# A change to a kernel

A Trainium2 kernel in Tile. Each change is traced through the code before it is run; then its result is given, and at the end why.

## The inputs

From the reference program:

~~~python
D_MODEL = 1024
BATCH = 1
SEQ = 256
DEPTH = 2
CHUNK = 64
Q_BLOCK = 128
HEAD_DIM = 64
FOX_HEADS = 8
FOX_DIM = FOX_HEADS * HEAD_DIM
GLA_HEADS = 4
GLA_DK = 64
GLA_DV = 128
GLA_QK = GLA_HEADS * GLA_DK
GLA_V = GLA_HEADS * GLA_DV
GLA_RANK = 16
GLA_TAU = 16.0
MIX_WIDTH = FOX_DIM + GLA_V
IN_COLS = 3 * FOX_DIM + FOX_HEADS + 2 * GLA_QK + 2 * GLA_V + GLA_RANK
S5_GROUP = 16
S5_GROUPS = D_MODEL // S5_GROUP
S5_STATE = 64
D_FF = 2816
N_EXPERTS = 8
TOP_K = 2
EXPERT_FF = 2816
N_EVEN = (DEPTH + 1) // 2
N_ODD = DEPTH // 2
EPS = 1e-6
kernel_name = "fox_gla_s5_moe_adaln_hybrid"
~~~

The reference program's inputs, by name, type and shape:

~~~text
x: float32 [1, 256, 1024]
c: float32 [1, 1024]
e_norm_mix: float32 [1, 1024]
e_mod_mix_w: float32 [1, 1024, 3072]
e_mod_mix_b: float32 [1, 3072]
e_w_in: float32 [1, 1024, 3096]
e_fox_fb: float32 [1, 8]
e_gla_w2: float32 [1, 16, 256]
e_gla_b2: float32 [1, 256]
e_gla_norm: float32 [1, 128]
e_w_o: float32 [1, 1024, 1024]
e_norm_ffn: float32 [1, 1024]
e_mod_ffn_w: float32 [1, 1024, 3072]
e_mod_ffn_b: float32 [1, 3072]
e_ffn_gate: float32 [1, 1024, 2816]
e_ffn_up: float32 [1, 1024, 2816]
e_ffn_down: float32 [1, 2816, 1024]
o_norm_mix: float32 [1, 1024]
o_mod_mix_w: float32 [1, 1024, 3072]
o_mod_mix_b: float32 [1, 3072]
o_w_in: float32 [1, 1024, 1024]
o_lam_re: float32 [1, 64, 64]
o_lam_im: float32 [1, 64, 64]
o_log_dt: float32 [1, 64]
o_b_re: float32 [1, 64, 64, 16]
o_b_im: float32 [1, 64, 64, 16]
o_c_re: float32 [1, 64, 16, 64]
o_c_im: float32 [1, 64, 16, 64]
o_d_skip: float32 [1, 1024]
o_w_glu: float32 [1, 1024, 1024]
o_w_o: float32 [1, 1024, 1024]
o_norm_ffn: float32 [1, 1024]
o_mod_ffn_w: float32 [1, 1024, 3072]
o_mod_ffn_b: float32 [1, 3072]
o_router: float32 [1, 1024, 8]
o_exp_gate: float32 [1, 8, 1024, 2816]
o_exp_up: float32 [1, 8, 1024, 2816]
o_exp_down: float32 [1, 8, 2816, 1024]
final_norm: float32 [1024]
~~~

## The kernel

This version passes the check below. Parts that the changes do not touch are left out, as marked.

~~~python
import math
from contextlib import ExitStack
import numpy as np
import concourse.bass as bass
import concourse.tile as tile
from concourse import mybir
F32 = mybir.dt.float32
F32R = mybir.dt.float32r
I32 = mybir.dt.int32
AF = mybir.ActivationFunctionType
OP = mybir.AluOpType
AX = mybir.AxisListType
D = 1024
# ... lines 14 to 16 left out
NE = 8
# ... lines 18 to 94 left out
class Stream:
# ... lines 96 to 100 left out
        self.raw, self.hl = {}, {}
        self.waiting = self.split = 0
# ... lines 103 to 111 left out
        slot = self.free.pop(0)
        if slot[1] is None:
            return slot[0], slot
        return slot[0].tile([128, self.width], F32, name=name, tag=slot[1], bufs=max(slot[2], 1)), slot
# ... lines 116 to 134 left out
    def prep_next(self, later=False):
# ... lines 136 to 138 left out
        raw, slot = self.raw.pop(i)
# ... lines 140 to 155 left out
        def rest():
            if kind not in MODS:
                nc.vector.tensor_tensor(out=lo, in0=raw, in1=hi.bitcast(F32), op=OP.subtract)
            if slot[2]:
                self.free.append(slot)
            self.fill()
# ... lines 162 to 187 left out
class Trunk:
# ... lines 189 to 204 left out
        for fn in self.sched.pop(self.u, []):
# ... lines 206 to 210 left out
    def ps(self, shape=None):
        self.npsum += 1
        return self.psum.tile(shape or [128, 512], F32, name=f"ps{self.npsum}", tag="ps", bufs=self.nps)
# ... lines 214 to 218 left out
    def mod_unit(self, key, raw):
        m, sec, k = key
        nc = self.nc
        raw = raw.rearrange("p a n -> p (a n)")
# ... lines 223 to 276 left out
    def gate_diag(self, m):
# ... lines 278 to 285 left out
    def gate_mm(self):
# ... lines 287 to 292 left out
    def gate_out(self, tag="gate"):
# ... lines 294 to 430 left out
    def mixer(self):
        nc, at = self.nc, self.at
# ... lines 433 to 436 left out
        u0 = self.u
        on = lambda u, fn: self.on(u0 + u, fn)
# ... lines 439 to 497 left out
        for par, part, u in ((0, 0, 15), (1, 0, 16), (0, 1, 16), (1, 1, 17), (0, 2, 17), (1, 2, 18)):
# ... lines 499 to 522 left out
        nc, at = self.nc, self.at
# ... lines 524 to 531 left out
    def gate_act(self, i):
        nc, at = self.nc, self.at
# ... lines 534 to 538 left out
        nc.scalar.activation(x, x, AF.Exp, scale=-1.0)
        nc.scalar.activation(x, x, AF.Ln, bias=self.ones[:, 0:1])
    def gate_sum(self):
        nc, at = self.nc, self.at
# ... lines 543 to 546 left out
        v.tensor_tensor(out=self.fm, in0=self.fm, in1=self.fa, op=OP.subtract)
        self.dump("bl", self.bl)
    def forget(self):
        nc, at, cs = self.nc, self.at, self.cst
# ... lines 551 to 561 left out
    def level(self, l):
        nc, at, bl = self.nc, self.at, self.bl
# ... lines 564 to 568 left out
        E, B = v(e), v(bl)
        sub = lambda o, x, y: nc.vector.tensor_tensor(out=o, in0=x, in1=y, op=OP.subtract)
        if l <= 64:
            mid = B[:, :, 0, l - 1:l].to_broadcast([128, 256 // l, l])
            sub(E[:, :, 0, :], mid, B[:, :, 0, :])
            if l < 64:
                sub(E[:, :, 1, :], B[:, :, 1, :], mid)
            else:
                nc.vector.tensor_copy(E[:, :, 1, :], B[:, :, 1, :])
# ... lines 578 to 594 left out
    def gla_scores(self, par, part):
        nc, at = self.nc, self.at
        zz = {l: z.rearrange("p (b s) -> p b s", b=2) for l, z in self.zz.items()}
        mm = lambda o, x, y: nc.tensor.matmul(o, x, y, start=True, stop=True)
        if (par, part) == (0, 0):
# ... lines 600 to 603 left out
        P = slice(64 * par, 64 * par + 64)
        bk = self.gb[par, part] = self.ps()
        if part == 0:
            v1 = bk[:, 0:256].rearrange("p (b c) -> p b c", b=2)
            v2 = bk[:, 256:512].rearrange("p (b t c) -> p b t c", b=2, t=2)
            for b in range(2):
                mm(v1[:, b, :], zz[128][P, b, 0:128], zz[128][P, b, 128:256])
                for t in range(2):
                    o = 128 * t
                    mm(v2[0:64, b, t, :], zz[64][P, b, o:o + 64], zz[64][P, b, o + 64:o + 128])
            return
        if part == 1:
            v3 = bk[:, 0:128].rearrange("p (b t c) -> p b t c", b=2, t=2)
            for b in range(2):
                for i in range(4):
                    o = 64 * i
                    q = o % 128
                    mm(v3[q:q + 32, b, i // 2, :], zz[32][P, b, o:o + 32], zz[32][P, b, o + 32:o + 64])
        for j in range(3 * part - 3, 3 * part):
# ... lines 623 to 625 left out
            w = bk[:, c:c + 128].rearrange("p (b t c) -> p b t c", b=2, t=2)
            for b in range(2):
                for t in range(2):
                    for i in range(4):
                        o = 128 * t + 32 * i
                        mm(w[32 * i:32 * i + 32, b, t, :], x[P, b, o:o + 32], y[P, b, o:o + 32])
    def gla_mask(self, par, part):
        nc, at = self.nc, self.at
        bk = self.gb.pop((par, part))
        AT = self.AT.rearrange("p (b r) t c -> p r b t c", r=2)
        if part == 0:
            AXv = self.AX.rearrange("p (b r) c -> p r b c", r=2)
            nc.scalar.copy(AXv[:, par], bk[:, 0:256].rearrange("p (b c) -> p b c", b=2))
            v2 = bk[:, 256:512].rearrange("p (b t c) -> p b t c", b=2, t=2)
            for b in range(2):
                nc.scalar.copy(AT[0:64, par, b, :, 64:128], v2[0:64, b])
            return
        if part == 1:
            v3 = bk[:, 0:128].rearrange("p (b t c) -> p b t c", b=2, t=2)
            for b in range(2):
                for q in (0, 64):
                    nc.scalar.copy(AT[q:q + 32, par, b, :, q + 32:q + 64], v3[q:q + 32, b])
            self.gdl[par] = at.tile([128, 4, 32, 6], F32, name="dl", tag="dl", bufs=2)
        dl = self.gdl[par]
        for j in range(3 * part - 3, 3 * part):
            c = 128 + 128 * (j % 3)
            nc.vector.tensor_tensor(out=dl[:, :, :, j], in0=bk[:, c:c + 128].rearrange("p (n c) -> p n c", c=32),
                                    in1=self.lvl[:, j, :].unsqueeze(1).to_broadcast([128, 4, 32]), op=OP.mult)
        if part == 2:
            self.gds[par] = at.tile([128, 4, 32], F32, name="ds", tag="ds", bufs=2)
            nc.vector.tensor_reduce(out=self.gds[par], in_=dl, axis=AX.X, op=OP.add)
    def gla_place(self, par):
# ... lines 658 to 660 left out
        for i in range(4):
            for b in range(2):
                R = slice(32 * i, 32 * i + 32)
                (nc.scalar.copy if b else nc.vector.tensor_copy)(AT[R, par, b, :, R], dv[R, b])
    def gla_pv(self):
        nc = self.nc
        self.go = [self.ps([128, 4, 128]) for _ in range(2)]
# ... lines 668 to 675 left out
        nc, at = self.nc, self.at
# ... lines 677 to 698 left out
    def gla_T(self):
        nc = self.nc
        self.gt = []
        for h2 in range(2):
            p = self.ps([128, 2, S])
            for j in range(2):
                for t in range(2):
                    nc.tensor.transpose(p[:, j, 128 * t:128 * t + 128], self.sg[:, t, 2 * h2 + j, :], self.ident)
            self.gt.append(p)
    def parts(self, hi, lo, x):
        self.nc.scalar.activation(hi, x, AF.Copy)
        self.nc.vector.tensor_tensor(out=lo, in0=x, in1=hi.bitcast(F32), op=OP.subtract)
# ... lines 711 to 714 left out
    def fox_begin(self):
        kp, at = self.keep, self.at
# ... lines 717 to 725 left out
    def fox_scores(self, par, which):
        nc = self.nc
        P = slice(64 * par, 64 * par + 64)
        for i in which:
            w, hps = (128, range(4)) if i == 0 else (S, range(2 * i - 2, 2 * i))
            rows = slice(0, 128) if i == 0 else slice(128, 256)
            b = self.ps([128, 512 // w, w])
            for j, hp in enumerate(hps):
                nc.tensor.matmul(b[:, j, :], self.fq[P, hp, rows], self.fk[P, hp, 0:w], start=True, stop=False)
                nc.tensor.matmul(b[:, j, :], self.Lc[P, hp, rows], self.Rc[P, 0:w], start=False, stop=True)
            self.fb_banks[par, i] = b
    def fox_mask(self, par, which):
        nc = self.nc
        ca = self.cst[:, C_CAUS:C_CAUS + 128]
        for i in which:
            b, w = self.fb_banks.pop((par, i)), self.fox_view(par, i)
            if i:
                nc.scalar.copy(w[:, :, 0:128], b[:, :, 0:128])
# ... lines 744 to 770 left out
    def fox_T(self, hp):
        nc = self.nc
        for q in range(2):
            h = 2 * hp + q
            pt = self.ps()
            nc.tensor.transpose(pt[:, 0:128], self.P0[:, h, :], self.ident)
            nc.tensor.transpose(pt[:, 128:256], self.P1[:, h, 0:128], self.ident)
            nc.tensor.transpose(pt[:, 256:384], self.P1[:, h, 128:256], self.ident)
            self.PT[h] = pt
    def fox_Tout(self, hp):
        nc = self.nc
        for q in range(2):
            h = 2 * hp + q
            t = self.at.tile([128, 384], F32, name="PT", tag="PT", bufs=4)
            (nc.vector.tensor_copy if q else nc.scalar.copy)(t, self.PT[h][:, :384])
            self.PT[h] = t
    def fox_PV(self, hp):
        nc = self.nc
        o = self.ps()
# ... lines 790 to 797 left out
    def ffn(self):
        nc, kp = self.nc, self.keep
        hh, hl = self.h
        down = [[self.ps() for _ in range(2)] for _ in range(2)]
        nb = FF // 256
        hid = {}
        def gate_up(i):
            g = self.ps([128, 2, S])
            self.ws_units(("fg", i), 2, hh, hl, g)
            s = kp.tile([128, 2, S], F32, name="fsil", tag="t2k", bufs=4)
            self.after(G1, lambda: nc.scalar.activation(s, g, AF.Silu))
            u = self.ps([128, 2, S])
            self.ws_units(("fu", i), 2, hh, hl, u)
            h = kp.tile([128, 2, S], F32, name="fh", tag="t2k", bufs=4)
            self.after(G2, lambda: nc.vector.tensor_tensor(out=h, in0=u, in1=s, op=OP.mult))
            hid[i] = h
        def split(i, hi, lo):
# ... lines 815 to 818 left out
            self.after(hi, lambda: nc.scalar.activation(a, h, AF.Copy))
            self.after(lo, lambda: nc.vector.tensor_tensor(out=b, in0=h, in1=a.bitcast(F32), op=OP.subtract))
# ... lines 821 to 833 left out
        for i in range(1, nb):
            if i == nb - 1:
                self.after(1, lambda: self.gate_diag("e_mod_ffn"))
                self.after(3, self.gate_mm)
                self.after(4, self.gate_out)
# ... lines 839 to 844 left out
    def s5_dt(self, x, K):
# ... lines 846 to 865 left out
        v.tensor_tensor(out=n, in0=n, in1=h, op=OP.subtract)
        yield
        for i, y in enumerate((h, n)):
# ... lines 869 to 873 left out
    def s5_tables(self, u0):
        nc, s5, kp, I = self.nc, self.s5, self.keep, self.ins
# ... lines 876 to 878 left out
        on = lambda u, fn: self.on(u0 + u, fn)
# ... lines 880 to 890 left out
        def params():
            tt(x, lr, dtc, OP.mult)
            tt(th, li, dtc, OP.mult)
            a.activation(t1, x, AF.Tanh, scale=0.5)
# ... lines 895 to 904 left out
        def params2():
            a.activation(si, th, AF.Sin)
            a.activation(s2, th, AF.Sin, scale=0.5)
# ... lines 908 to 919 left out
        def params4():
# ... lines 921 to 927 left out
            tt(t1, t1, t2, OP.subtract)
# ... lines 929 to 931 left out
        def c_expand():
            for h in range(2):
                P = slice(64 * h, 64 * h + 64)
                a.copy(st["Cx"][P, 0, :, h, :], bc[P, 2])
                a.activation(st["Cx"][P, 1, :, h, :], bc[P, 3], AF.Copy, scale=-1.0)
        B = lambda z, n=16: z.unsqueeze(2).to_broadcast([128, z.shape[1], n])
        cb = lambda z, sl: B(z[:, sl])
        def cmul(o_r, o_i, x_r, x_i, y_r, y_i, tmp):
            tt(o_r, x_r, y_r, OP.mult, g)
            tt(tmp, x_i, y_i, OP.mult, g)
            tt(o_r, o_r, tmp, OP.subtract, g)
# ... lines 943 to 960 left out
        def hc_out(q, t):
            sl = slice(8 * q, 8 * q + 8)
            for h in range(2):
                P = slice(64 * h, 64 * h + 64)
                Hv = self.H[P].rearrange("p r i (t h k) -> p r i t h k", t=4, h=2)
                a.copy(Hv[:, sl, 0, t, h, :], st["HC"][P, t % 2, 0])
                a.activation(Hv[:, sl, 1, t, h, :], st["HC"][P, t % 2, 1], AF.Copy, scale=-1.0)
        def expand(u):
            for i in range(2):
                for h in range(2):
                    P = slice(64 * h, 64 * h + 64)
                    (v.tensor_copy if h else a.copy)(
                        st["X"][P, i].rearrange("p r t h k -> p (r t) h k")[:, :, h, :],
                        st["GC"][P, i, 4 * u:4 * u + 4].rearrange("p r t k -> p (r t) k"))
        def g_T(i):
            p = st["gT"] = self.ps([128, 4, 128])
            for r in range(4):
                nc.tensor.transpose(p[:, r, :], st["X"][:, i, r].rearrange("p t h k -> p (t h k)"), self.ident)
        def g_out(q, u, i):
            r0 = 8 * q + 4 * u
            (v.tensor_copy if i else a.copy)(self.G[:, r0:r0 + 4, i, :], st["gT"])
        def lag(q, u):
            p = st["lg"] = self.ps()
# ... lines 984 to 989 left out
        def lag_out():
            st["lgs"] = st["tmp"][1]
            a.copy(st["lgs"], st["lg"][:, 0:128])
        def lag_T(u):
            if u == 0:
                st["R"] = self.ps([128, 8, 32])
            nc.tensor.transpose(st["R"].rearrange("p r c -> p (r c)")[:, 128 * u:128 * u + 128], st["lgs"], self.ident)
        def l_out(q):
            sl = slice(8 * q, 8 * q + 8)
            R = st["Rs"]
            a.copy(R, st["R"])
            d = kp.tile([128, 8, 32], F32, name="s5d", tag="t2k", bufs=4)
            tt(d[96:128], self.ident[96:128, 96:128].unsqueeze(1).to_broadcast([32, 8, 32]),
               dsk[96:128, sl].unsqueeze(2).to_broadcast([32, 8, 32]), OP.mult)
            tt(R[96:128], R[96:128], d[96:128], OP.add)
            for t, s0, d0, n in ((3, 0, 0, 128), (2, 32, 0, 32), (2, 64, 32, 32), (2, 96, 64, 32), (1, 64, 0, 64),
                                 (0, 96, 0, 32)):
                (v.tensor_copy if n > 32 else a.copy)(self.L[d0:d0 + n, sl, 32 * t:32 * t + 32], R[s0:s0 + n])
        def e_begin():
            E = self.E = s5.tile([128, 2, 32, 64], F32, name="E", tag="E")
# ... lines 1010 to 1012 left out
            tt(c4[:, 0], c4[:, 0], c4[:, 1], OP.subtract)
# ... lines 1014 to 1016 left out
            tt(c4[:, 2], c4[:, 2], c4[:, 3], OP.subtract)
# ... lines 1018 to 1022 left out
        def e_double(k):
# ... lines 1024 to 1030 left out
            tt(wr, wr, wi, OP.subtract, g)
# ... lines 1032 to 1034 left out
            cmul(E[:, 0, :, k:2 * k], E[:, 1, :, k:2 * k], E[:, 0, :, 0:k], E[:, 1, :, 0:k], B(wr, k), B(wi, k),
# ... lines 1036 to 1038 left out
        for i, fn in enumerate((params, params1, params2, params3, params4)):
            on(10 + i, fn)
# ... lines 1041 to 1076 left out
        for i, k in enumerate((2, 4, 8, 16, 32)):
            on(t0 + 1 + i, lambda k=k: e_double(k))
    def s5_core(self):
        nc, kp = self.nc, self.keep
# ... lines 1081 to 1086 left out
        T = lambda n: kp.tile([128, 8, 64], F32, name=n, tag="t2k", bufs=4)
        def u_out(q, bank):
# ... lines 1089 to 1091 left out
            for j in range(4):
                for t in range(4):
                    a.copy(Uv[32 * t:32 * t + 32, :, j, :], src[32 * j:32 * j + 32, :, :, t])
        def state_in(q):
            st["bu", q] = bu = [self.ps([128, 8, 64]) for _ in range(2)]
# ... lines 1097 to 1109 left out
        def rotate(q):
# ... lines 1111 to 1119 left out
            tt(m3, m3, m4, OP.subtract, g)
        def scan(q):
# ... lines 1122 to 1129 left out
            tt(sr[:, 0, :, 1:64], m1[:, :, 0:63], m3[:, :, 0:63], OP.subtract, g)
# ... lines 1131 to 1133 left out
        def state_out(q):
            y = st["y", q] = self.ps([128, 8, 64])
# ... lines 1136 to 1141 left out
        def gelu(q):
            y = st["y", q]
            k = st["k", q] = kp.tile([128, 8, 64], F32, name="k", tag="hid", bufs=2)
            a.activation(k, y, AF.Square, scale=math.sqrt(0.044715))
            v.scalar_tensor_tensor(out=k, in0=k, scalar=1.0, in1=y, op0=OP.add, op1=OP.mult)
            a.activation(k, k, AF.Tanh, scale=math.sqrt(2.0 / math.pi))
        def gelu2(q):
# ... lines 1149 to 1152 left out
            for j in range(4):
                for t in range(4):
                    o, i = dst[32 * j:32 * j + 32, 2 * q:2 * q + 2, :, t], kv[32 * t:32 * t + 32, :, j, :]
                    if j < YJ[q]:
                        a.activation(o, i, AF.Copy, scale=0.5)
# ... lines 1158 to 1161 left out
        def split(q):
            sl = slice(2 * q, 2 * q + 2)
            self.parts(self.yh[:, sl], self.yl[:, sl], self.yf[:, sl])
        u0 = self.u
        for q in range(4):
            bank = self.ps([128, 2, S])
            self.ws_units(("si", q), 2, hh, hl, bank)
            u_out(q, bank)
            u = u0 + 2 * q + 2
# ... lines 1171 to 1177 left out
        self.yh, self.yl = self.hT_tiles()
        split(0)
        self.gb = [self.ps([128, 2, S]) for _ in range(4)]
        for r in range(4):
            if r == 3:
                yield
            for h in range(2):
                wh, wl = self.st.take(("sg", r, h))
                for q in (2 * h, 2 * h + 1):
                    for f in range(2):
                        c = 256 * (q % 2) + 128 * f
                        for kk in range(2):
                            k = 2 * r + kk
                            self.mm3(self.gb[q][:, f, :], wh[:, kk, c:c + 128], wl[:, kk, c:c + 128],
                                     self.yh[:, k, :], self.yl[:, k, :], start=(k == 0 and f == 0),
# ... lines 1193 to 1197 left out
    def glu(self, q):
        nc, kp = self.nc, self.keep
        if q == 0:
            self.zh = self.ex.tile([128, NCH, S], F32R, name="zh", tag="z", bufs=2)
            self.zl = self.ex.tile([128, NCH, S], F32R, name="zl", tag="z", bufs=2)
        sl = slice(2 * q, 2 * q + 2)
        t = kp.tile([128, 2, S], F32, name="sgt", tag="t2k", bufs=4)
        nc.scalar.activation(t, self.gb[q], AF.Tanh, scale=0.5)
        nc.vector.scalar_tensor_tensor(out=t, in0=t, scalar=1.0, in1=self.yf[:, sl], op0=OP.add, op1=OP.mult)
        nc.scalar.activation(self.zh[:, sl], t, AF.Copy, scale=0.5)
        nc.vector.scalar_tensor_tensor(out=self.zl[:, sl], in0=t, scalar=0.5, in1=self.zh[:, sl].bitcast(F32),
                                       op0=OP.mult, op1=OP.subtract)
    def logits(self):
        nc = self.nc
        A, sh = self.cols["o_mod_ffn", 1], self.cols["o_mod_ffn", 0]
        self.hr = [self.keep.tile([128, NCH, 128], F32, name=f"hr{t}", tag="acc", bufs=2) for t in range(2)]
        def step(t, c2):
            for k in (2 * c2, 2 * c2 + 1):
# ... lines 1216 to 1219 left out
                else:
                    nc.scalar.activation(h, p, AF.Identity, bias=sh[:, k:k + 1], scale=A[:, k:k + 1])
            if (t, c2) == (1, 3):
                self.xn = self.keep.tile([128, 2, D], F32, name="xn", tag="xn", bufs=1)
# ... lines 1224 to 1227 left out
    def warm(self, n):
        if not n:
            return
        p = self.ps()
        for _ in range(n):
            self.nc.tensor.matmul(p[:, 0:128], self.ones, self.ident, start=True, stop=True)
    def route(self):
        nc, kp, ex = self.nc, self.keep, self.ex
# ... lines 1236 to 1241 left out
        for i in range(3):
            lend(ex, 2, "rawi", "hl2", 3)
        self.st.fill()
        lg = self.ps()
# ... lines 1246 to 1253 left out
        self.xTs = ex.tile([128, 2, NCH, 128], F32, name="xTs", tag="z", bufs=2)
        self.st.fill()
        sm = lambda n, w=8: ex.tile([128, 2, w], F32, name=n)
# ... lines 1257 to 1259 left out
        c = kp.tile([128, 2, 8, 16], F32, name="rcmp", tag="t2k", bufs=4)
        r = ex.tile([128, 2, 8, 1], F32, name="rrank")
# ... lines 1262 to 1266 left out
        for t in range(2):
            tt(c[:, t, :, 8:16], c[:, t, :, 8:16], low, OP.mult)
        r = r.rearrange("p t e o -> p t (e o)")
        v.tensor_reduce(out=r.rearrange("p t e -> p (t e)"), in_=c.rearrange("p t e f -> p (t e) f"), axis=AX.X,
                        op=OP.add)
        v.tensor_scalar(out=sel, in0=r, scalar1=1.5, scalar2=None, op0=OP.is_lt)
        p = self.ps()
        tri = self.cst[:, C_TRI:C_TRI + 128]
        nc.tensor.matmul(p[:, 0:8], tri, sel[:, 0, :], start=True, stop=True)
        nc.tensor.matmul(p[:, 8:16], tri, sel[:, 1, :], start=True, stop=False)
        nc.tensor.matmul(p[:, 8:16], self.ones, sel[:, 0, :], start=False, stop=True)
        nc.tensor.matmul(p[:, 16:24], self.ones, sel[:, 0, :], start=True, stop=False)
        nc.tensor.matmul(p[:, 16:24], self.ones, sel[:, 1, :], start=False, stop=True)
        self.warm(WL[4])
# ... lines 1281 to 1287 stand in the diff
        ci = self.ci = ex.tile([128, 9], I32, name="rci")
        cm = ex.tile([128, 9], F32, name="rcm")
        v.tensor_copy(cm[:, 0:8], p[:, 16:24])
        v.tensor_reduce(out=cm[:, 8:9], in_=cm[:, 0:8], axis=AX.X, op=OP.max)
        v.tensor_copy(ci, cm)
        self.gates = sm("rgate")
        top = lambda m, z: v.tensor_reduce(out=m.rearrange("p t o -> p (t o)"), in_=z, axis=AX.X, op=OP.max)
        ts = lambda o, x, y, z, op0, op1: v.tensor_scalar(out=o, in0=x, scalar1=y, scalar2=z, op0=op0, op1=op1)
        steps = (
            lambda: ts(e1, r, 0.5, None, OP.is_lt, OP.bypass),
            lambda: top(m1, l),
            lambda: tt(e2, sel, e1, OP.subtract),
            lambda: v.scalar_tensor_tensor(out=l.rearrange("p t e -> p (t e)"), in0=e1.rearrange("p t e -> p (t e)"),
                                           scalar=-3e38, in1=l.rearrange("p t e -> p (t e)"), op0=OP.mult, op1=OP.add),
            lambda: top(m2, l),
            lambda: tt(w, m1, m2, OP.subtract),
            lambda: a.activation(w, w, AF.Tanh, scale=0.5),
# ... lines 1305 to 1309 left out
            lambda: tt(self.gates, e1, e2, OP.add),
        )
        def most():
            self.most = nc.values_load(ci[0:1, 8:9], min_val=0, max_val=S,
                                       skip_runtime_bounds_check_because="a count of the 256 tokens")
        self.queue = [[60, most]] + [[SM0 + i // SMN, fn] for i, fn in enumerate(steps)]
    def count(self, e):
        self.cnt[e] = self.nc.values_load(self.ci[0:1, e:e + 1], min_val=0, max_val=S,
                                          engines=[mybir.EngineType.PE],
                                          skip_runtime_bounds_check_because="a count of the 256 tokens")
    def select(self, e):
        P = self.P[e] = self.ex.tile([128, 2, 128], F32, name="P", tag="P", bufs=2)
        for t in range(2):
            self.nc.vector.tensor_scalar(out=P[:, t, :], in0=self.cst[:, C_IOTA:C_IOTA + 128],
                                         scalar1=self.pos[:, t, e:e + 1], scalar2=None, op0=OP.is_equal)
        self.xT[e] = self.xTs[:, e % 2]
    def gather(self, e, part):
        p = self.gat[part] = self.ps([128, 4, 128])
        for j in range(4):
            k = 4 * part + j
            for t in range(2):
                self.nc.tensor.matmul(p[:, j, :], self.xn[:, t, 128 * k:128 * k + 128], self.P[e][:, t, :],
                                      start=(t == 0), stop=(t == 1))
    def gather_out(self, e, part):
        nc, p = self.nc, self.gat.pop(part)
        A, sh = self.cols["o_mod_ffn", 1], self.cols["o_mod_ffn", 0]
        for j in range(4):
            k = 4 * part + j
            o = self.xT[e][:, k, :]
            if e == 0 and j % 2:
                nc.vector.tensor_scalar(out=o, in0=p[:, j, :], scalar1=A[:, k:k + 1], scalar2=sh[:, k:k + 1],
# ... lines 1341 to 1379 stand in the diff
        hid = ex.tile([128, 2, 4, 256], F32, name="eh", tag="z", bufs=2)
        eh, hT = hid[:, 0], hid[:, 1]
        cg = lambda j: slice(32 * j, 32 * j + 32)
        bank = lambda n: self.psum.tile([128, 512], F32, name=n, tag=n, bufs=1)
        gu, dn = [bank(f"gu{i}") for i in range(4)], [bank(f"dn{i}") for i in range(2)]
        self.gu, self.dn = gu, dn
        for z in gu:
            mm(z, self.zr[:, 0:128], self.zr, start=True, stop=True)
        def group(e, units, emit):
            rs = []
            for u, key in enumerate(units):
                raw, slot = st.take_raw(key)
                rs.append((raw[:, 0], slot))
                emit(0, u, rs[-1][0])
                self.run_queue()
            self.by_tiles(e, lambda i: [emit(i, u, r[0]) for u, r in enumerate(rs)])
            st.release([r[1] for r in rs])
        def gate_up(e, b):
            xT = self.xT[e]
            def wide(o):
                def emit(i, k, raw):
                    for j in range(4):
# ... lines 1402 to 1408 stand in the diff
                        if u < 8:
                            mm(gu[i][cg(j), 128 * h:128 * h + 128], xT[:, u, cg(i)], w, start=(u == h == 0),
                               stop=False)
                        else:
                            mm(gu[i][cg(j), 256:384], xT[:, 2 * u - 16 + h, cg(i)], w, start=False,
                               stop=(u == 11 and h == 1))
            if b < 2:
# ... lines 1416 to 1422 stand in the diff
                nc.vector.tensor_tensor(out=eh[:, i, 0:w], in0=gu[i][:, w:2 * w], in1=eh[:, i, 0:w], op=OP.mult)
                if b == 2:
                    o = eh[64:128, i, 128:256]
                    nc.scalar.activation(o, gu[i][0:64, 256:384], AF.Silu)
                    nc.vector.tensor_tensor(out=o, in0=gu[i][64:128, 256:384], in1=o, op=OP.mult)
        def trans(b):
            for x in range(2):
                p = self.ps([128, 2, 256])
                for i in range(2):
                    nc.tensor.transpose(p[:, i, 0:128], eh[:, 2 * x + i, 0:128], self.ident)
                    if b < 2:
                        nc.tensor.transpose(p[:, i, 128:256], eh[:, 2 * x + i, 128:256], self.ident)
                    else:
                        nc.tensor.transpose(p[:, i, 128:192], eh[64:128, 2 * x + i, 128:256], self.ident[64:128, 64:128])
                w = 256 if b < 2 else 192
                (nc.vector.tensor_copy if x else nc.scalar.copy)(hT[:, 2 * x:2 * x + 2, 0:w], p[:, :, 0:w])
        def down(e, b):
            n = 8 if b < 2 else 6
            if b == 0:
                for z in dn:
                    mm(z, self.zr[:, 0:128], self.zr, start=True, stop=False)
            def emit(i, f, raw):
                c = (128 * (f % 2) + 32 * (f // 2)) if b < 2 else 32 * f
                for j in range(4):
                    mm(dn[i // 2][cg(j), 256 * (i % 2):256 * (i % 2) + 256], hT[:, i, c:c + 32],
                       raw[:, 256 * j:256 * j + 256], start=False, stop=False)
            group(e, [("down", e, b, f) for f in range(n)], emit)
            if b == 2:
                for z in dn:
                    mm(z, self.zr[:, 0:128], self.zr, start=False, stop=True)
        self.count(0)
# ... lines 1454 to 1461 stand in the diff
            for b in range(3):
                gate_up(e, b)
                if prev:
                    down(*prev)
# ... lines 1466 to 1485 stand in the diff
        nc.sync.dma_start(out=self.fin, in_=self.ins["final_norm"].rearrange("(o d) -> o d", o=1)
                          .to_broadcast([128, D]))
# ... lines 1488 to 1493 stand in the diff
    def overflow(self):
        nc, kp, ex, I = self.nc, self.keep, self.ex, self.ins
        v, a = nc.vector, nc.scalar
        A, sh = self.cols["o_mod_ffn", 1], self.cols["o_mod_ffn", 0]
        cur = ex.tile([128, 1], F32, name="ocur")
        v.memset(cur, 1.0)
        with self.tc.If(self.most > 128):
            with self.tc.For_i(0, NE, 1) as e:
                oh = ex.tile([128, 8], F32, name="ooh")
                v.tensor_scalar(out=oh, in0=self.cst[:, C_IOTA:C_IOTA + 8], scalar1=cur, scalar2=None, op0=OP.is_equal)
                v.tensor_scalar(out=cur, in0=cur, scalar1=1.0, scalar2=None, op0=OP.add)
                pc = ex.tile([128, 2, 2], F32, name="opc")
                tmp = ex.tile([128, 2, 8], F32, name="otmp")
                for i, z in enumerate((self.pos, self.gates)):
                    v.tensor_tensor(out=tmp, in0=z, in1=oh.unsqueeze(1).to_broadcast([128, 2, 8]), op=OP.mult)
                    v.tensor_reduce(out=pc[:, i, :], in_=tmp, axis=AX.X, op=OP.add)
                P = kp.tile([128, 2, 128], F32, name="oP", tag="t2k", bufs=4)
                v.tensor_scalar(out=pc[:, 0, :], in0=pc[:, 0, :], scalar1=-128.0, scalar2=None, op0=OP.add)
                for t in range(2):
                    v.tensor_scalar(out=P[:, t, :], in0=self.cst[:, C_IOTA:C_IOTA + 128], scalar1=pc[:, 0, t:t + 1],
                                    scalar2=None, op0=OP.is_equal)
                xT = self.xTs[:, 0]
                for k in range(NCH):
                    p = self.ps()
                    for t in range(2):
                        nc.tensor.matmul(p[:, 0:128], self.xn[:, t, 128 * k:128 * k + 128], P[:, t, :],
                                         start=(t == 0), stop=(t == 1))
                    a.activation(xT[:, k, :], p[:, 0:128], AF.Identity, bias=sh[:, k:k + 1], scale=A[:, k:k + 1])
                p = self.ps()
                B = kp.tile([128, 2, 128], F32, name="oB", tag="t2k", bufs=4)
                for t in range(2):
                    nc.tensor.transpose(p[:, 128 * t:128 * t + 128], P[:, t, :], self.ident)
                v.tensor_copy(B.rearrange("p t j -> p (t j)"), p[:, 0:256])
                dn = self.dn
                raw = lambda n: self.rawpool.tile([128, D], F32, name=n, tag="raw", bufs=4)
                w3 = lambda n, f: (I[n][0, bass.ds(e, 1), :, 128 * f:128 * f + 128]
                                   .rearrange("o (k p) f -> p (o k) f", p=128))
                for f in range(FF // 128):
                    wg, wu, wd = raw("og"), raw("ou"), raw("od")
# ... lines 1533 to 1537 left out
                    b = self.ps()
                    for i, z in enumerate((gv, uv)):
                        for k in range(NCH):
                            nc.tensor.matmul(b[:, 128 * i:128 * i + 128], z[:, k, :], xT[:, k, :], start=(k == 0),
                                             stop=(k == NCH - 1))
                    h = kp.tile([128, 2, 128], F32, name="oh2", tag="t2k", bufs=4)
# ... lines 1544 to 1552 left out
                for t in range(2):
                    for x in range(2):
                        hs = slice(512 * x, 512 * x + 512)
                        p = self.ps()
                        nc.tensor.matmul(p, B[:, t, :], y[:, hs], start=True, stop=True)
                        v.scalar_tensor_tensor(out=self.X[:, t, hs], in0=p, scalar=pc[:, 1, t:t + 1],
                                               in1=self.X[:, t, hs], op0=OP.mult, op1=OP.add)
    def run_queue(self):
        todo, self.queue = self.queue, []
        for e in todo:
# ... lines 1563 to 1565 left out
            else:
                self.queue.append(e)
    def finish(self):
        nc, kp = self.nc, self.keep
        hs = lambda x: slice(512 * x, 512 * x + 512)
        o = lambda t, x: self.X[:, t, hs(x)]
        def scale(t, x):
# ... lines 1573 to 1576 left out
        for t in range(2):
            for x in range(2):
                if t:
                    z = kp.tile([128, 512], F32, name="zf", tag="t2k", bufs=4)
                self.scatter_out(NE - 1, 2 * t + x)
                self.square(t, x, self.ps())
            self.rstd(t)
        for x in range(2):
            scale(0, x)
            store(0, x)
        nc.vector.tensor_tensor(out=z, in0=o(1, 0), in1=self.fin[:, hs(0)], op=OP.mult)
        nc.scalar.activation(o(1, 0), z, AF.Copy, scale=self.r[1])
        store(1, 0)
        scale(1, 1)
        store(1, 1)
    def order(self):
        st, I = self.st, self.ins
# ... lines 1594 to 1612 left out
        rest = list(half(1))
        for (key, i, c0), n in zip(cols, START):
            st.add(*colunit(key, i, 0, c0))
            for _ in range(n):
                st.add(*rest.pop(0))
        assert not rest
        rest = list(mod("e_mod_mix", (2,))) + list(mod("e_mod_ffn", (0, 1, 2)))
        per, fr = 24 / 21.0, [0.0]
        def mix(key, ap):
            st.add(key, ap)
            fr[0] += per
            while fr[0] >= 1 and rest:
                fr[0] -= 1
                st.add(*rest.pop(0))
# ... lines 1627 to 1639 left out
        rest += list(mod("o_mod_mix", (0, 1, 2))) + list(mod("o_mod_ffn", (0, 1, 2)))
        per = len(rest) / (65.0 - FR)
# ... lines 1642 to 1656 left out
        assert not rest
# ... lines 1658 to 1664 left out
        assert not rest
        for k in range(NCH):
            st.add(("so", k), I["o_w_o"][0, 128 * k:128 * k + 128, :].unsqueeze(1))
        for e in range(NE):
            for b in range(3):
                rows = lambda n, k: I[n][0, e, 128 * k:128 * k + 128, D * b:D * b + D].unsqueeze(1)
                if b < 2:
                    for n in ("o_exp_gate", "o_exp_up"):
                        for k in range(NCH):
                            st.add((n, e, b, k), rows(n, k), "raw")
                else:
                    for k in range(12):
                        st.add(("rest", e, b, k), I["o_exp_rest"][e, k].unsqueeze(1), "raw")
                if (e, b) != (0, 0):
                    self.down_units(*((e, b - 1) if b else (e - 1, 2)))
        self.down_units(NE - 1, 2)
    def down_units(self, e, b):
        for f in range(8 if b < 2 else 6):
            r0 = D * b + 128 * f
            self.st.add(("down", e, b, f), self.ins["o_exp_down"][0, e, r0:r0 + 128, :].unsqueeze(1), "raw")
    def build(self):
        tc, nc, I = self.tc, self.nc, self.ins
        with ExitStack() as ctx:
            self.keep = ctx.enter_context(tc.tile_pool(name="keep", bufs=1))
            self.rawpool = ctx.enter_context(tc.tile_pool(name="raw", bufs=1))
# ... lines 1690 to 1695 left out
            self.st.slots(self.rawpool, "raw", 4)
            self.order()
            at = ExitStack()
            self.at = at.enter_context(tc.tile_pool(name="at", bufs=1))
# ... lines 1700 to 1707 left out
            with tc.tile_pool(name="s5", bufs=1) as self.s5:
# ... lines 1709 to 1715 left out
            self.ex = ctx.enter_context(tc.tile_pool(name="ex", bufs=1))
            self.wr = self.ex.tile([128, NCH, NE], F32, name="wrt")
            nc.gpsimd.dma_start(out=self.wr, in_=I["o_router"][0].rearrange("(k p) e -> p k e", p=128))
            self.st.slots(self.ex, "raw2", 15)
            self.st.fill()
            self.st.hl_slots = self.st.hl_slots + [(self.ex, "hl2", 3)] * 3
            self.st.look = LOOK
            next(core)
            for n in ("hT_hi", "hT_lo"):
                self.st.lend(self.keep.tile([128, 2, D], F32, name=n, tag=n, bufs=1), False)
# ... lines 1726 to 1733 left out
    def setup(self):
        nc, I, kp = self.nc, self.ins, self.keep
# ... lines 1736 to 1740 left out
        self.ident = self.cst[:, C_ID:C_ID + 128]
# ... lines 1742 to 1745 left out
    def start(self):
        nc, I, kp = self.nc, self.ins, self.keep
# ... lines 1748 to 1769 left out
        p = self.ps()
        nc.tensor.transpose(p[:, 0:128], vec, self.ident)
# ... lines 1772 to 1775 left out
        for i, m in enumerate(NORMS):
# ... lines 1777 to 1781 left out
        for tt in range(2):
            for h in range(2):
                y = kp.tile([128, 512], F32, name="yg", tag="t2k", bufs=4)
# ... lines 1785 to 1794 left out
        xT = kp.tile([128, 2, 512], F32, name="xT", tag="gate", bufs=1)
        for tt in range(2):
            for k in range(4, 8, 2):
                c = slice(128 * k - 512, 128 * k - 256)
                nc.scalar.copy(xT[:, tt, c].rearrange("p (k t) -> p k t", k=2), self.pb[tt, k])
            self.pT[tt][4:] = [xT[:, tt, 128 * k:128 * k + 128] for k in range(4)]
# ... lines 1801 to 1810 left out
        nc, I, at = self.nc, self.ins, self.at
# ... lines 1812 to 1823 left out
    def small_parts(self):
        nc = self.nc
        t = self.keep.tile([128, 2, D], F32R, name="smallw", tag="xn", bufs=1)
# ... lines 1827 to 1831 left out
    def small_product(self, ks, p=None):
        hh, hl = self.h
        wh, wl = self.small_hl
        p = p or self.ps()
# ... lines 1836 to 1859 left out
~~~

## The check

Each version is built for the chip and then run in the instruction-level simulator with its race detector on. The run must end, and the outputs must be finite and agree with the reference within bounds. A version can fail by a data race, a semaphore race, a deadlock, NaN or inf, wrong values, a read of memory that it has not written, or a refusal by the build. The simulator fills memory that was never written with NaN and refuses most reads of bytes that still belong to an earlier tile. Tile gives a tile its slot at its first write; tiles of one tag take their slots in the order in which the code first writes them, while other ready work may be reordered; a deadlock over slots is found when the kernel is built.

## Change 1, to the kernel above

~~~diff
--- before.py
+++ after.py
@@ -1281,7 +1281,7 @@
         self.pos = sm("rpos")
         v.scalar_tensor_tensor(out=self.pos.rearrange("p t e -> p (t e)"), in0=p[:, 0:16], scalar=1.0,
                                in1=sel.rearrange("p t e -> p (t e)"), op0=OP.add, op1=OP.mult)
-        self.P, self.xT, self.B, self.sc, self.cnt, self.gat = {}, {}, {}, {}, {}, {}
+        self.P, self.xT, self.B, self.sc, self.cnt, self.gat, self.w, self.yp = {}, {}, {}, {}, {}, {}, {}, {}
         self.zr = ex.tile([128, 512], F32R, name="zr")
         g.memset(self.zr.bitcast(F32), 0.0)
         self.select(0)
@@ -1341,39 +1341,47 @@
                                         op0=OP.mult, op1=OP.add)
             else:
                 nc.scalar.activation(o, p[:, j, :], AF.Identity, bias=sh[:, k:k + 1], scale=A[:, k:k + 1])
-    def back_in(self, e):
+    def back(self, e):
+        p = self.bk = self.ps()
         for t in range(2):
-            self.nc.vector.tensor_scalar(out=self.P[e][:, t, :], in0=self.P[e][:, t, :],
-                                         scalar1=self.gates[:, t, e:e + 1], scalar2=None, op0=OP.mult)
-    def back(self, e):
-        self.bk = self.ps()
+            self.nc.tensor.transpose(p[:, 128 * t:128 * t + 128], self.P[e][:, t, :], self.ident)
         for t in range(2):
-            self.nc.tensor.transpose(self.bk[:, 128 * t:128 * t + 128], self.P[e][:, t, :], self.ident)
+            self.nc.tensor.matmul(p[:, 256:257], self.P[e][:, t, :], self.gates[:, t, e:e + 1], start=(t == 0),
+                                  stop=(t == 1))
     def back_out(self, e):
-        B = self.B[e] = self.ex.tile([128, 2, 128], F32, name="B", tag="B", bufs=2)
-        self.nc.scalar.copy(B.rearrange("p t j -> p (t j)"), self.bk[:, 0:256])
+        B = self.B[e] = self.ex.tile([128, 2, 128], F32R, name="B", tag="B", bufs=2)
+        w = self.w[e] = self.ex.tile([128, 1], F32, name="wslot", tag="wslot", bufs=2)
+        self.nc.scalar.activation(B.rearrange("p t j -> p (t j)"), self.bk[:, 0:256], AF.Copy)
+        self.nc.scalar.copy(w, self.bk[:, 256:257])
     def rows(self, e, i):
         for j in range(4):
             js, cs = slice(32 * j, 32 * j + 32), slice(256 * j, 256 * j + 256)
             o = 256 * (i % 2)
             self.nc.vector.tensor_tensor(out=self.y[32 * i:32 * i + 32, cs], in0=self.dn[i // 2][js, o:o + 256],
                                          in1=self.gate[js, cs], op=OP.mult)
+    def rows_hi(self, e, x):
+        h = self.keep.tile([128, 512], F32R, name="yh", tag="t2k", bufs=4)
+        self.yp[x] = [h]
+        self.nc.scalar.activation(h, self.y[:, 512 * x:512 * x + 512], AF.Copy, scale=self.w[e])
+    def rows_lo(self, e, x):
+        l = self.keep.tile([128, 512], F32R, name="yl", tag="t2k", bufs=4)
+        self.nc.vector.scalar_tensor_tensor(out=l, in0=self.y[:, 512 * x:512 * x + 512], scalar=self.w[e],
+                                            in1=self.yp[x][0].bitcast(F32), op0=OP.mult, op1=OP.subtract)
+        self.yp[x].append(l)
     def scatter(self, e, i, p=None):
         t, x = divmod(i, 2)
         p = self.sc[i] = self.ps() if p is None else p
-        self.nc.tensor.matmul(p, self.B[e][:, t, :], self.y[:, 512 * x:512 * x + 512], start=True, stop=True)
+        for n, y in enumerate(self.yp[x]):
+            self.nc.tensor.matmul(p, self.B[e][:, t, :], y, start=(n == 0), stop=(n == 1))
     def scatter_out(self, e, i):
         t, x = divmod(i, 2)
         X = self.X[:, t, 512 * x:512 * x + 512]
         self.nc.vector.tensor_tensor(out=X, in0=self.sc.pop(i), in1=X, op=OP.add)
     def by_tiles(self, e, body):
         n = self.cnt[e]
-        with self.tc.If(n > 32):
-            body(1)
-            with self.tc.If(n > 64):
-                body(2)
-                with self.tc.If(n > 96):
-                    body(3)
+        for i in range(1, 4):
+            with self.tc.If(n > 32 * i):
+                body(i)
     def experts(self):
         nc, ex, st, mm = self.nc, self.ex, self.st, self.nc.tensor.matmul
         do = lambda n, fn, *args: self.queue.append([n, lambda: fn(*args)])
@@ -1402,7 +1410,9 @@
                         mm(gu[i][cg(j), o:o + 256], xT[:, k, cg(i)], raw[:, 256 * j:256 * j + 256],
                            start=(o == 0 and k == 0), stop=(o > 0 and k == NCH - 1))
                 return emit
-            def rest(i, u, raw):
+            def rest(u0):
+                return lambda i, u, raw: rest_unit(i, u0 + u, raw)
+            def rest_unit(i, u, raw):
                 for h in range(2):
                     for j in range(4):
                         w = raw[:, 512 * h + 128 * j:512 * h + 128 * j + 128]
@@ -1416,7 +1426,8 @@
                 for n, o in (("o_exp_gate", 0), ("o_exp_up", 256)):
                     group(e, [(n, e, b, k) for k in range(NCH)], wide(o))
             else:
-                group(e, [("rest", e, b, k) for k in range(12)], rest)
+                for u in range(0, 12, 4):
+                    group(e, [("rest", e, b, u + k) for k in range(4)], rest(u))
             for i in range(4):
                 w = 256 if b < 2 else 128
                 nc.scalar.activation(eh[:, i, 0:w], gu[i][:, 0:w], AF.Silu)
@@ -1454,8 +1465,7 @@
         for part in range(2):
             self.gather(0, part)
             self.gather_out(0, part)
-        for n, fn, a in ((18, self.back_in, (0,)), (20, self.back, (0,)), (21, self.back_out, (0,)),
-                         (24, self.gate_diag, ("o_mod_ffn",)), (26, self.gate_mm, ()), (27, self.gate_out, ())):
+        for n, fn, a in ((24, self.gate_diag, ("o_mod_ffn",)), (26, self.gate_mm, ()), (27, self.gate_out, ())):
             do(n, fn, *a)
         prev = None
         for e in range(NE):
@@ -1466,20 +1476,23 @@
                     if prev[1] == 2:
                         for i in range(4):
                             do(1 + i, self.rows, prev[0], i)
-                            do(6 + i, self.scatter, prev[0], i)
-                            do(7 + i, self.scatter_out, prev[0], i)
+                        for x in range(2):
+                            do(5 + x, self.rows_hi, prev[0], x)
+                            do(6 + x, self.rows_lo, prev[0], x)
+                        for n, i in enumerate((0, 2, 1, 3)):
+                            do(8 + 2 * n, self.scatter, prev[0], i)
+                            do(9 + 2 * n, self.scatter_out, prev[0], i)
                 trans(b)
                 prev = e, b
-                if b == 1 and e + 1 < NE:
-                    do(1, self.select, e + 1)
-                    do(2, self.count, e + 1)
-                    for part in range(2):
-                        do(3 + 2 * part, self.gather, e + 1, part)
-                        do(4 + 2 * part, self.gather_out, e + 1, part)
-                if b == 0 and e:
-                    do(12, self.back_in, e)
-                    do(14, self.back, e)
-                    do(15, self.back_out, e)
+                if b == 1:
+                    do(9, self.back, e)
+                    do(10, self.back_out, e)
+                    if e + 1 < NE:
+                        do(1, self.select, e + 1)
+                        do(2, self.count, e + 1)
+                        for part in range(2):
+                            do(3 + 2 * part, self.gather, e + 1, part)
+                            do(4 + 2 * part, self.gather_out, e + 1, part)
         while self.queue:
             self.run_queue()
         self.fin, _ = st.slot("fin")
@@ -1488,6 +1501,9 @@
         down(*prev)
         for i in range(4):
             self.rows(NE - 1, i)
+        for x in range(2):
+            self.rows_hi(NE - 1, x)
+            self.rows_lo(NE - 1, x)
         self.overflow()
         for i in range(4):
             self.scatter(NE - 1, i, gu[i])
~~~

### Trace

1. The diff, hunk by hunk.
   - `route`: two new dictionaries, `self.w` and `self.yp`.
   - `back_in` is gone. `back` transposes the unscaled `P[e]` into columns 0:256 of a `ps` bank and adds a two-step matmul `P[e]^T @ gates` into column 256.
   - `back_out`: `B` becomes F32R. A new `[128, 1]` tile `w` has tag `wslot`, bufs 2.
   - `rows_hi` and `rows_lo`: new F32R `[128, 512]` tiles `yh` and `yl`, from pool `keep`, tag `t2k`, bufs 4.
   - `scatter`: two F32R matmuls over `self.yp[x]` replace one F32 matmul.
   - `by_tiles`: three sibling Ifs replace the nested ones.
   - `rest`: one group of 12 raw units becomes three groups of 4.
   - Queue: new offsets for `rows_hi`, `rows_lo`, `scatter` and `scatter_out`. `back` moves to `b == 1`.
   - Tail: `rows_hi` and `rows_lo` for x = 0, 1 run before `self.overflow()`, and the scatters stay after it.

2. `back`. Operands of the new matmul: `P[e][:, t, :]` is F32 with 128 tokens by 128 slots, and `gates[:, t, e:e + 1]` is F32 `[128, 1]`. The output `p[:, 256:257]` is one fp32 column on 128 partitions, so the shapes agree. Does `start=(t == 0)` damage the transposes in columns 0:256 of that bank? The Trainium skill's PSUM page says that the first matmul of a group clears written bits over the bank and leaves data alone. Nothing accumulates onto 0:256 later. The second matmul finds its column's bit set and adds. The result is each slot's gate, and 0 for an empty slot.

3. Are `gates` written before `back(0)`? The old `back_in(0)` read them at queue offset 18. The new `back(0)` is queued after `gate_up(0, 0)` and `gate_up(0, 1)`, each of which makes 8 + 8 calls of `run_queue`, and then waits 9 more. That is later than before. `select(2)` needs a third `P` and comes in `gate_up(1, 2)`, after `back(0)` in `gate_up(0, 2)`. The two `P` slots suffice.

4. `back_out` writes `B` and `w` from the bank before another `back` renames `self.bk`. `w[e]` is written in `gate_up(e, 2)`, its readers run in `gate_up(e + 1, 1)`, and `w[e + 1]` is written in `gate_up(e + 1, 2)`. At most two are live, against bufs 2. `B` has the same life. Readers follow writers for e = 0, for e = 3 and for e = 7, where `back(7)` at offset 9 falls within the 12 units of `gate_up(7, 2)`.

5. Types. `B` holds 0 and 1, exact in any rounding. `yh` is the scaled row rounded to F32R, and `yl` is `y * w - yh`, so the pair carries the product. Both matmul operands are F32R. `scale=self.w[e]` and `scalar=self.w[e]` are fp32 per-partition pointers in SBUF, which both engines take. All inputs of `rows_lo` start at partition 0, so the Vector hang over differing quadrants does not arise.

6. `scatter` accumulates with `start=(n == 0)` and `stop=(n == 1)` over a list of two. Is the list complete by then? The offsets are `rows_hi` 5 and 6, `rows_lo` 6 and 7, first scatter 8. Each x list has two entries. The last `scatter_out` is at 15, inside the 16 units of `gate_up(e, 1)`. `down(e, 0)` rewrites `dn` only after that, while `rows` read `dn` at 1 to 4.

7. `by_tiles`. For n = 70, the old nesting ran bodies 1 and 2, and the siblings run 1 (70 > 32) and 2 (70 > 64) and not 3. The set is the same for any n. `cnt[e]` is last used in `down(e, 2)`, in iteration (e + 1, 0), before `count(e + 2)`.

8. `rest`. `rest(u0)` passes `u0 + u`. `start=(u == h == 0)` holds only for u0 = 0, u = 0, h = 0, and `stop` at 11 only in the third group. Keys are taken in the order 0..11, which is the order of `st.add`. For i > 0 the sequence 0..3, 4..7, 8..11 hits the same bank `gu[i]` with one start. Queue work between groups uses `ps` banks, not `gu`. This closes.

9. `t2k` inside the loop. The four tiles `yh0`, `yh1`, `yl0`, `yl1` fill all four slots of the tag from offset 7 until the scatters. In program order the scatters come at 8, 10, 12 and 14, before the next `rows_hi`. No printed line of the queued work in that window takes another `t2k` tile, apart from what omitted helpers may do. The slots come free through scatters that wait on nothing behind them.

10. `t2k` at the tail. The order is: `rows_hi(7, 0)`, `rows_lo(7, 0)`, `rows_hi(7, 1)`, `rows_lo(7, 1)`, `self.overflow()`, then `self.scatter(NE - 1, i, gu[i])` for i = 0..3. After the four writes, all 4 slots are owned. The last readers of every one are the scatters: i = 0 and 2 read `yp[0]`, i = 1 and 3 read `yp[1]`. Does `overflow` need a slot of this tag? It has `P = kp.tile([128, 2, 128], F32, name="oP", tag="t2k", bufs=4)`, then `oB` and `oh2` under the same tag, where `kp` is `self.keep`, the pool of `yh` and `yl`. `oP` is first written by the `is_equal` loop inside `If(self.most > 128)` and `For_i`.

11. Is that code built even when no expert exceeds 128 tokens? The branch is on a run-time register, so its body is always scheduled and needs slots at build. The block's `t2k` tiles wait for the release of `yh0`..`yl1`, and that release waits for scatters coded after the If.

12. Could the scatters be moved ahead of the If? Their operands `B[7]`, `yp` and `gu[i]` have no printed dependence on the block. But the block is scheduled as one unit, nothing outside can be interleaved into it, and the scatters sit in the straight code behind it. Once the block is entered, `oP` has no free slot and no instruction in it can free one. Escape would require the readers of `yh0`..`yl1` to be hoisted over the whole control-flow block. The earlier code had nothing of `t2k` live across `overflow`: `scatter` read `self.y` and `self.B`, whose tags are other ones.

13. Remaining tail. `scatter_out` in `finish` reads `self.sc[i]`, the `gu` banks. `zf` takes a `t2k` slot only after the scatters in code order. No further fault there.

14. Weighing. Arithmetic, flags, queue offsets and the If rewrite all close. One fault stands: four `t2k` tiles are held across `overflow()`, whose first `t2k` tile needs one of the same four slots, and their releasing scatters come later. It does not depend on data and would be met while slots are allocated. The forecast is a slot deadlock found at the build. The doubt is only whether the scheduler hoists the scatters over the block.

Verdict before the run: it deadlocks (chance of passing: 8 in 100).

### Result

The version deadlocked.

~~~text
DeadlockException: Deadlock detected!
Tile oP_18530 (needed by I-18508, BassTileConditionalBlock from kernel.py::1516) is waiting for a slot of tag 't2k' of pool 'keep' (bufs=4); all of that tag's slots are held by yh_18498, yh_18502, yl_18500, yl_18504.
If the tiles on a line above must be live at the same time, raise bufs= for their tag or give some of them another tag.
  line 1872, in kernel: with tile.TileContext(nc) as tc:
~~~

## Trying a fix

Steps 10 to 12 found this fault. The message's holders yh_18498, yh_18502, yl_18500 and yl_18504 are the four tail tiles, filling tag 't2k' of pool 'keep' (bufs=4); oP_18530, needed by the conditional block I-18508 in `overflow`, waits for a slot of that tag.

~~~diff
--- before.py
+++ after.py
@@ -1502,8 +1502,8 @@
         for i in range(4):
             self.rows(NE - 1, i)
+        self.overflow()
         for x in range(2):
             self.rows_hi(NE - 1, x)
             self.rows_lo(NE - 1, x)
-        self.overflow()
         for i in range(4):
             self.scatter(NE - 1, i, gu[i])
~~~

No `yh` or `yl` is live when `oP`, `oB` and `oh2` need slots, and the scatters follow the split at once. `rows` still empties `dn` before `overflow` reuses it. `self.y` must survive the block, as the earlier scatter already required; `w[7]` now does too, in its own tag. Exactly four 't2k' tiles are needed before `zf`. The remaining risk is a second slot or precision fault that the deadlock hid. Chance of passing: 86 in 100.

The patched version passed the check.

The run confirms that the slot deadlock is gone and that the outputs pass; the patched version was not run on a chip. The patch cures the fault. It gives up having the split of `y` done before the block, so those four operations now follow `self.overflow()`. They read `self.y` after the block, and the lines that define the `y` inside `overflow` are left out; nor is it printed whether the run entered the block. That `self.y` survives a block that is taken therefore rests on lines not shown, as it did for the `scatter` before the change. The scatters into `gu[i]` could instead precede the block, since its printed lines leave `gu` alone; left-out lines would have to agree.

## Why change 1 failed

The deciding rule is Tile's: a slot comes free only after its tile's last accessor, a conditional block is scheduled as one unit, and here the scatters, those last accessors, were scheduled behind it. The block is built whatever the token counts are, so a slot needed inside it cannot wait for a reader that is scheduled behind it. Before the change, the tail's `scatter` read `self.y` and `self.B`, so it kept no `t2k` tile alive across `overflow`.

On a chip. The build stops while the instructions are being ordered, so no program exists and nothing reaches a chip.

The trace in hindsight. The forecast was right, and steps 10 to 12 decided it. The run settles the doubt in step 14 whether the scatters would be hoisted over the block: they were not. Step 9 rested partly on omitted helpers. The patched version keeps the in-loop queue offsets, the sibling Ifs and the three `rest` groups, and its pass agrees with the closings of steps 6 to 8, though no run tested those hunks alone.

To carry over. When a change adds tiles of a shared tag whose last readers come after a conditional block, count the live tiles against `bufs` at the block's entry and search its body for tiles of the same tag, even if the branch is not expected to be taken.
